# A change to a kernel

A Trainium2 kernel in raw Bass. Each change is traced through the code before it is run; then its result is given, and at the end why.

## The inputs

From the reference program:

~~~python
D_MODEL = 1024
BATCH = 1
SEQ = 512
DEPTH = 2
N_MIXERS = 3
N_A = len(range(0, DEPTH, N_MIXERS))
N_B = len(range(1, DEPTH, N_MIXERS))
N_C = len(range(2, DEPTH, N_MIXERS))
N_SUBLAYERS = 3
N_MOD = 3
CONV_WIDTH = 31
N_HEADS = 16
HEAD_DIM = D_MODEL // N_HEADS
Q_BLOCK = 128
POOL_WINDOWS = (2, 4, 8, 16)
POOL_GROUPS = len(POOL_WINDOWS)
POOL_GROUP_DIM = D_MODEL // POOL_GROUPS
D_FF = ((8 * D_MODEL // 3 + 127) // 128) * 128
EPS = 1e-6
kernel_name = "hybrid_conv_stickbreak_pool_macaron"
_drawn_inputs = setup_inputs
def setup_inputs(seed: int = 0) -> dict:
    key = jax.random.key(seed)
    ks = jax.random.split(key, 26)
    n = lambda k, shape, s: jax.random.normal(k, shape, jnp.float32) * s
    D, F, G = D_MODEL, D_FF, POOL_GROUP_DIM
    return {
        "x": n(ks[0], (BATCH, SEQ, D), 1.0),
        "c": n(ks[1], (BATCH, D), 1.0),
        "cond_w": n(ks[2], (D, D), D ** -0.5),
        "cond_b": n(ks[3], (D,), 0.02),
        "ada_w": n(ks[4], (DEPTH, D, N_SUBLAYERS * N_MOD * D), 0.1 * D ** -0.5),
        "ada_b": n(ks[5], (DEPTH, N_SUBLAYERS * N_MOD * D), 0.02),
        "norm_g": 1.0 + n(ks[6], (DEPTH, N_SUBLAYERS, D), 0.02),
        "ffn_w1": n(ks[7], (DEPTH, 2, D, F), D ** -0.5),
        "ffn_w3": n(ks[8], (DEPTH, 2, D, F), D ** -0.5),
        "ffn_w2": n(ks[9], (DEPTH, 2, F, D), F ** -0.5),
        "a_w_in": n(ks[10], (N_A, D, 2 * D), D ** -0.5),
        "a_b_in": n(ks[11], (N_A, 2 * D), 0.02),
        "a_dw": n(ks[12], (N_A, CONV_WIDTH, D), CONV_WIDTH ** -0.5),
        "a_dw_b": n(ks[13], (N_A, D), 0.02),
        "a_ln_g": 1.0 + n(ks[14], (N_A, D), 0.02),
        "a_ln_b": n(ks[15], (N_A, D), 0.02),
        "a_w_out": n(ks[16], (N_A, D, D), D ** -0.5),
        "a_b_out": n(ks[17], (N_A, D), 0.02),
        "b_w_qkv": n(ks[18], (N_B, D, 3 * D), D ** -0.5),
        "b_q_g": 1.0 + n(ks[19], (N_B, HEAD_DIM), 0.02),
        "b_k_g": 1.0 + n(ks[20], (N_B, HEAD_DIM), 0.02),
        "b_w_o": n(ks[21], (N_B, D, D), D ** -0.5),
        "p_w": n(ks[22], (N_C, POOL_GROUPS, G, G), G ** -0.5),
        "p_b": n(ks[23], (N_C, POOL_GROUPS, G), 0.02),
        "p_scale": 1.0 + n(ks[24], (N_C, D), 0.1),
    }
def setup_inputs(seed=0):
    import zlib
    import numpy as np
    out = dict(_drawn_inputs(seed))
    spreads = {}
    factors = {'cond_b': 8.0,
     'a_b_in': 4.394,
     'a_ln_g': 4.194,
     'a_ln_b': 4.71,
     'a_b_out': 2.816,
     'b_q_g': 8.0,
     'b_k_g': 22.63}
    for name, (base, spread) in spreads.items():
        noise = np.random.default_rng([zlib.crc32(name.encode()), seed]).standard_normal(out[name].shape)
        drawn = base * np.exp(spread * noise) if base else spread * noise
        out[name] = __import__('jax').numpy.asarray(drawn.astype(out[name].dtype))
    for name, factor in factors.items():
        out[name] = (out[name] * factor).astype(out[name].dtype)
    return out
~~~

## The kernel

This version passes the check below. Parts that the changes do not touch are left out, as marked.

~~~python
from contextlib import ExitStack
import numpy as np
import concourse.bass as bass
from concourse import mybir
F32 = mybir.dt.float32
F32R = mybir.dt.float32r
U32 = mybir.dt.uint32
ALU = mybir.AluOpType
ACT = mybir.ActivationFunctionType
P = 128
S = 512
D = 1024
F = 2816
KD = D // P
KF = F // P
HF = KF // 2
W = 31
PB = [5] * KD
TV = [W - 4 * b for b in PB]
PB_AT = [4 * sum(PB[:c]) for c in range(KD)]
PBM = max(PB)
PIVOT = 4
CENTRED = {5: (0, 1, 2), 6: (3, 4, 5), 7: (6,)}
HEADS = 16
HD = D // HEADS
EPS = 1e-6
EXP_LN_SET = 6
NEG = -1.0e30
SIGNLESS = 0x7FFFFFFF
SLAB = KD * 2 * P
DOWN = HF * P
GW = 512
NFFN = 4
PIECE = [slice(512, 1280), slice(0, 512)]
QL = S + (S - P) + P + (S - 2 * P)
N_UP = [0, 50, 88, 142]
N_DOWN = [n + KF for n in N_UP]
N_CONV = N_DOWN[0] + 2 * KD
N_OUT = N_CONV + KD
N_QKV = N_DOWN[2] + 2 * KD
N_WO = N_QKV + 12
assert N_UP[1] == N_OUT + 4 and N_UP[2] == N_DOWN[1] + 2 * KD and N_UP[3] == N_WO + 4
VEC = {}
# ... lines 44 to 48 left out
NVEC = _at
START_ROWS = [6, 6, 6, 7, 7, 7]
STEP0 = sum(START_ROWS)
Q_FFN = [6, 20, 31]
Q_BODIES = [11, 11, 7, 0]
N_SPLIT = [0, 10, 20]
Q_DOWN = 17
ENTRY = {1: 0, 3: 1, 4: 2, 5: 3, 6: 4}
FIRST = {1: N_CONV, 3: N_UP[1], 4: N_UP[2], 5: N_QKV, 6: N_UP[3]}
FFN_ENTRY = [None, 3, 4, 6]
MODS = {1: (0, 1), 3: (0, 2), 4: (1, 0), 5: (1, 1), 6: (1, 2)}
def trunk(nc, x_in, up_in, down_in, mix_in, ada_in, vec_in, dw_in, dwb_in, con_in, ind_in, sel_in, out):
    ctx = ExitStack()
    with ctx:
        def sb(name, shape, dt=F32):
            return ctx.enter_context(nc.sbuf_tensor(name, shape, dt))
        def sem(name):
            return ctx.enter_context(nc.semaphore(name))
        x = sb("x", [P, KD, S])
        act_tmp = sb("act_tmp", [P, 2, S])
        with nc.sbuf_tensor("sq_tmp", [P, 2, S], F32) as sq_tmp:
            pass
        parts = sb("parts", [P, 2, S], F32R)
        ss = sb("ss", [P, S])
        ada_acc = sb("ada_acc", [P, GW])
        acc_hi, acc_lo = parts[:, 0, :], parts[:, 1, :]
        fac_hi, fac_lo = parts[:, 0, :], parts[:, 1, :]
        ident = sb("ident", [P, P])
        ones = sb("ones", [P, P])
# ... lines 78 to 94 left out
        with ExitStack() as scope:
            def ov(name, shape, dt=F32):
                return scope.enter_context(nc.sbuf_tensor(name, shape, dt))
# ... lines 98 to 113 left out
            v_odd = ov("v_odd", [P, S])
            v_sum = ov("v_sum", [P, S])
            prod = ov("prod", [P, KD, S])
            u_blk = ov("u_blk", [P, 2, 4, S + PBM - 1])
            taps_w = ov("taps_w", [P, 2, 4 * PBM * 32])
            eye_blk = ov("eye_blk", [P, 32])
            dw = ov("dw", [P, KD, W])
            dw_blk = ov("dw_blk", [P, 4 * sum(PB)])
        with ExitStack() as scope:
            qk_s = ov("qk_s", [P, 2, 4, S], F32R)
            sp_hi = ov("sp_hi", [P, QL], F32R)
            ov("pad_c", [P, 3 * SLAB - 2 * 4 * S - QL])
            sp_abs = ov("sp_abs", [P, 2, QL])
            sp_lo = ov("sp_lo", [P, QL], F32R)
            a_f = ov("a_f", [P, 4, QL])
            qk = ov("qk", [P, 2 * KD, S])
            v_f = ov("v_f", [P, 4, D])
            con = ov("con", [P, 4, P], F32R)
        with ExitStack() as scope:
            ov("pad_e", [P, 4 * SLAB])
            e_hi = ov("e_hi", [P, KD, S], F32R)
            e_lo = ov("e_lo", [P, KD, S], F32R)
            ov("pad_f", [P, 2 * (KF - KD) * S - 2 * S])
            up_tmp = [ov(f"up_tmp{i}", [P, S])[:, :] for i in range(2)]
        with ExitStack() as scope:
            ov("pad_d", [P, 3 * SLAB])
            sel = ov("sel", [P, KD, P], F32R)
            y = ov("y", [P, 4, S])
            y_hi = ov("y_hi", [P, S], F32R)
            y_lo = ov("y_lo", [P, S], F32R)
            sel_f = ov("sel_f", [P, KD, P])
            con_f = ov("con_f", [P, 4, P])
            ind = ov("ind", [P, KD, 32])
            sq_qk = ov("sq_qk", [P, 2, S])
        ps = ctx.enter_context(nc.psum_tensor("ps", [P, 8, S], F32))
        pair = [[ps[:, 0, :], ps[:, 1, :]], [ps[:, 2, :], ps[:, 3, :]]]
        down_ps = [ps[:, 4, :], ps[:, 5, :]]
        row = ps[:, 6, :]
        ada_ps = ps[:, 7, 0:8]
        mean_row = ps[:, 7, :]
        pivot_row = ps[:, 6, :]
        ln_sq, ln_sum = ps[:, 4, 0:4], ps[:, 0, 0:4]
        pivot_ps = ps[:, 7, 0:4]
        pivot_col, off_sq = st[:, 24:28], st[:, 28:32]
        zps = ps[:, :, :].rearrange("p b s -> p (b s)")
# ... lines 159 to 169 left out
        slab_done = sem("slab_done")
# ... lines 171 to 221 left out
        tapw_done = sem("tapw_done")
        tapp_done = sem("tapp_done")
        v_done = sem("v_done")
        pad_done = sem("pad_done")
        vsum_step = sem("vsum_step")
        mean_done = sem("mean_done")
        vc_done = sem("vc_done")
        yact_done = sem("yact_done")
        conr_done = sem("conr_done")
        qk_done = sem("qk_done")
        qksq_done = sem("qksq_done")
        ind_done = sem("ind_done")
        yv_done = sem("yv_done")
        ysq_done = sem("ysq_done")
        yn_step = sem("yn_step")
        y_done = sem("y_done")
        bc_done = sem("bc_done")
        qkn_done = sem("qkn_done")
        vf_done = sem("vf_done")
        qg_done = sem("qg_done")
        qkhi_done = sem("qkhi_done")
        qklo_done = sem("qklo_done")
        z_done = sem("z_done")
# ... lines 245 to 255 left out
        def vcol(name, i, n=1):
            return vec[:, VEC[name] + i:VEC[name] + i + n]
        def mod(layer, sub, which, i=0, n=KD):
            at = ((layer * 3 + sub) * 3 + which) * KD + i
            return mods[:, at:at + n]
        def f32(ap):
            return ap.bitcast(F32)
        def z_of(t, p):
            base = 3 * S * (t % 2)
            return zps[:, base + PIECE[p].start:base + PIECE[p].stop]
        def spread_bank(b):
            return down_ps[b % 2] if b < KD or b >= 14 else ps[:, 6 + b % 2, :]
        def restack(queue, c, groups):
            queue.wait_ge(u_done, c + 1)
            if c >= 2:
                queue.wait_ge(tapp_done, c - 1)
            n = S + PB[c] - 1
            for g in groups:
                for j in range(4):
                    at = TV[c] + PB[c] * j
                    queue.dma_start(u_blk[32 * j:32 * j + 32, c % 2, g, 0:n],
                                    u[32 * g:32 * g + 32, c % 2, at:at + n]).then_inc(ublk_s[c % 2], 16)
        def h_parts(m):
            return 4 * m + (4 if m > 2 else 0)
        def h_odd_parts(m):
            return 4 * m - (4 if m > 2 else 0)
        def ss_steps(m):
            return 6 * m
        def entry(m):
            return (e_hi, e_lo) if m in (3, 6) else (h_hi, h_lo)
        shift_acc = act_tmp[:, 1, 0:2 * P]
        bias_ps = ps[:, 7, 16:18]
        def qk_square(c):
            return (sq_tmp if c % 4 >= 2 else sq_qk)[:, c % 2, :]
        def t_buf(c):
            return (sq_tmp if c % 4 >= 2 else act_tmp)[:, c % 2, :]
        @block.sync
        def _(sp):
            def load(n, src, cols=SLAB):
                if n >= 2:
                    sp.wait_ge(lo_done, n - 1)
                sp.dma_start(raw[n % 2][:, 0:cols], src).then_inc(raw_s[n % 2], 16)
            def load_ada(a):
                sp.wait_ge(ada_step, 4 * a + (STEP0 - 48))
                sp.dma_start(ada_raw[:, :, :].rearrange("p k n -> p (k n)"), ada_in[a, :, :]).then_inc(ada_s, 16)
            def up_loads(j, i, ada):
                for s in range(2):
                    sp.wait_ge(lo_done, N_UP[j] + 2 * i + s + 1)
                    sp.dma_start(raw[s][:, :], up_in[KF * j + 2 * i + 2 + s, :, :]).then_inc(raw_s[s], 16)
                    if ada:
                        load_ada(2 * (Q_FFN[j] + i) + s)
            def ffn_loads(j):
# ... lines 308 to 318 left out
                for lo_i, hi_i in ((1, 7), (7, KD)) if j == 0 else ((1, KD),):
                    with sp.Fori(lo_i, hi_i) as i:
                        for s in range(2):
                            sp.wait_ge(lo_done, N_DOWN[j] + 2 * i - 1 + s)
                            sp.dma_start(raw[s][:, 0:DOWN], down_in[2 * KD * j + 2 * i + s, :, :]) \
                                .then_inc(raw_s[s], 16)
                        if hi_i == 7:
                            load_ada(2 * Q_DOWN - 1 + i)
            sp.dma_start(vec[:, :], vec_in).then_inc(vec_s, 16)
            sp.dma_start(ident[:, :], con_in[:, 0, :]).then_inc(vec_s, 16)
            for a in range(12):
                g = a // 2 - 3
                if a >= 6:
                    sp.wait_ge(ada_step, sum(START_ROWS[:g]) + (START_ROWS[g] if a % 2 else 4))
                if a >= 6 and a % 2:
                    sp.wait_ge(start_pe, g + 1)
                sp.dma_start(stage[a % 6][:, :, :].rearrange("p k n -> p (k n)"), ada_in[a, :, :]) \
                    .then_inc(stage_s[a % 6], 16)
                if a == 5:
                    for i in range(2):
                        sp.dma_start(x[:, 4 * i:4 * i + 4, :], x_in[:, 4 * i:4 * i + 4, :]).then_inc(x_in_s[i], 16)
            for s in range(2):
                load(N_UP[0] + s, up_in[s, :, :])
            ffn_loads(0)
            for c in range(2):
                load(N_CONV + c, mix_in[c, :, :])
            sp.wait_ge(x_done, KD)
            sp.dma_start(dw[:, :, :], dw_in).then_inc(dw_s, 16)
            sp.dma_start(dw_blk[:, :], dwb_in).then_inc(dw_s, 16)
            for c in range(KD):
                load(N_CONV + c + 2, mix_in[c + 2, :, :])
# ... lines 350 to 357 left out
            ffn_loads(2)
            for s in range(12):
                load(N_QKV + s, mix_in[12 + s, :, :])
                if s == 1:
                    sp.wait_ge(x_done, 4 * KD)
                    sp.dma_start(con_f[:, :, :], con_in).then_inc(con_s, 16)
                    sp.dma_start(ind[:, :, :], ind_in).then_inc(con_s, 16)
                    sp.dma_start(sel_f[:, :, :], sel_in).then_inc(con_s, 16)
            load(N_WO, mix_in[24, :, :])
            sp.wait_ge(cum_done, 2 * HEADS)
            for i in range(1, 4):
                load(N_WO + i, mix_in[24 + i, :, :])
            for s in range(2):
                load(N_UP[3] + s, up_in[3 * KF + s, :, :])
            ffn_loads(3)
            for d in range(KD):
                sp.wait_ge(x_done, 5 * KD + d + 1)
                sp.dma_start(out[:, d, :], x[:, d, :]).then_inc(out_s, 16)
            sp.wait_ge(out_s, 16 * KD)
        @block.gpsimd
        def _(pool):
            pool.memset(eps_col, EPS).then_inc(ones_done, 1)
            pool.memset(ones[:, :], 1.0).then_inc(ones_done, 1)
            def squares(m, c):
                if c == 0 or c == KD - 1:
                    return
                pool.wait_ge(sq_done, KD * m + c + 1)
                if c > 1:
                    pool.wait_ge(ss_step, ss_steps(m) + c - 1)
                a = sq_tmp[:, 0, :] if c == 1 else ss[:, :]
                pool.tensor_tensor(ss[:, :], a, sq_tmp[:, c % 2, :], ALU.add).then_inc(ss_step, 1)
            def h_odds(m):
                for c in range(1, KD, 2):
                    pool.wait_ge(hhi_done, KD * m + c + 1)
                    pool.tensor_tensor(h_lo[:, c, :], t_buf(c), f32(h_hi[:, c, :]), ALU.subtract) \
                        .then_inc(h_odd_done, 1)
            def acc_lows(j, n):
                with pool.Fori(0, n) as i:
                    pool.wait_ge(acch_done, i + (N_SPLIT[j] + 1))
                    pool.tensor_tensor(acc_lo, ada_acc[:, :], f32(acc_hi), ALU.subtract).then_inc(accl_done, 1)
            for c in range(KD):
                squares(0, c)
# ... lines 400 to 404 left out
            def v_add(c):
                pool.wait_ge(v_done, c + 1)
                if c > 1:
                    pool.wait_ge(vsum_step, c - 1)
                if c == PIVOT:
                    pool.wait_ge(pivot_done, 1)
                a = v[:, 0, :] if c == 1 else v_sum[:, :]
                pool.tensor_tensor(v_sum[:, :], a, v[:, c, :], ALU.add).then_inc(vsum_step, 1)
            pool.wait_ge(eye_done, 4)
            pool.wait_ge(dw_s, 32)
            def tap_matrices(c):
                if c >= 2:
                    pool.wait_ge(tapp_done, c - 1)
                n = 4 * PB[c]
                pool.tensor_tensor(
                    taps_w[:, c % 2, 0:n * 32].rearrange("p (t m) -> p t m", t=n),
                    eye_blk[:, :].rearrange("p (t m) -> p t m", t=1).broadcast_to((P, n, 32)),
                    dw_blk[:, PB_AT[c]:PB_AT[c] + n].rearrange("p (t m) -> p t m", m=1).broadcast_to((P, n, 32)),
                    ALU.mult).then_inc(tapw_done, 1)
            def distance_add(c):
                pool.wait_ge(sq_done, KD * 2 + c + 1)
                if c > 1:
                    pool.wait_ge(ss_step, ss_steps(2) + c - 1)
                a = prod[:, 0, :] if c == 1 else ss[:, :]
                pool.tensor_tensor(ss[:, :], a, prod[:, c, :], ALU.add).then_inc(ss_step, 1)
            tap_matrices(0)
            for c in range(KD):
# ... lines 432 to 436 left out
                    if b >= 1:
                        distance_add(b)
            for m in range(3, 6):
                for c in range(KD):
                    squares(m, c)
                h_odds(m)
                if m < 5:
                    acc_lows(m - 2, min(Q_BODIES[m - 2], 10))
            def split_low(c):
                b = c % 2
                pool.wait_ge(qkhi_done, 2 * c + 1)
                pool.tensor_tensor(qk_s[:, b, 1, :], qk[:, c, :], f32(qk_s[:, b, 0, :]), ALU.subtract) \
                    .then_inc(qklo_done, 1)
                pool.wait_ge(qkhi_done, 2 * c + 2)
                pool.tensor_tensor(qk_s[:, b, 3, :], qk[:, KD + c, :], f32(qk_s[:, b, 2, :]), ALU.subtract) \
                    .then_inc(qklo_done, 1)
            for c in range(KD):
                split_low(c)
            for c in range(KD):
                squares(6, c)
            h_odds(6)
        @block.scalar
        def _(act):
            def hi(n, cols=SLAB):
                act.wait_ge(raw_s[n % 2], 16 * (n // 2 + 1))
                if n >= 2:
                    act.wait_ge(slab_done, n - 1)
                act.activation(wsp[n % 2][:, 0, 0:cols], raw[n % 2][:, 0:cols], ACT.Copy).then_inc(hi_done, 1)
            def square(m, c, src, ready, value):
                act.wait_ge(ready, value)
                if c >= 2:
                    act.wait_ge(ss_step, ss_steps(m) + max(1, c - 2))
                act.activation(sq_tmp[:, c % 2, :], src, ACT.Square).then_inc(sq_done, 1)
            def table():
                act.wait_ge(ones_done, 2)
                act.activation(st[:, 20:21], ones[:, 0:1], ACT.Sqrt)
            def root(m):
                if m == 2:
                    act.wait_ge(vec_step, 4 * m + 1)
                    act.activation(st[:, 4:8], st[:, 0:4], ACT.Sqrt).then_inc(sqrt_done, 1)
                    return
                act.wait_ge(stat_done, m + 1)
                act.activation(st[:, 4:8], row[:, 0:4], ACT.Sqrt, bias=eps_col, scale=1.0 / D) \
                    .then_inc(sqrt_done, 1)
            def entry_high(m, c):
                if c == 0:
                    act.wait_ge(gs_done, (m if m < 2 else m - 1) + 1)
                act.activation(entry(m)[0][:, c, :], x[:, c, :], ACT.Copy, scale=gs[:, c:c + 1]).then_inc(ehi_done, 1)
            def h_his(m, layer, sub):
                for c in range(KD):
                    act.wait_ge(t_done, KD * m + c + 1)
                    if m and entry(m)[0] is h_hi:
                        if c < KD - 1:
                            act.wait_ge(e_used, (KD - 1) * ENTRY[m] + c + 1)
                        else:
                            act.wait_ge(slab_done, FIRST[m] + 1)
                    shift = mod(layer, sub, 0, c, 1)
                    if c % 2:
# ... lines 495 to 499 left out
            def up_step(j, i, s, split=True, ada=False, first=None):
# ... lines 501 to 510 left out
                else:
                    act.wait_ge(slab_done, n + 1)
                    act.activation(tmp, pair[s][0], ACT.Silu).then_inc(silu_done, 1)
                act.wait_ge(g_full, KF * j + 2 * i + s + 1)
# ... lines 515 to 560 left out
            def distance(c):
                act.wait_ge(cen_done, c + 1)
                act.activation(prod[:, c, :], prod[:, c, :], ACT.Square).then_inc(sq_done, 1)
# ... lines 564 to 594 left out
            def out_steps(n0, m, nxt):
                for i in range(4):
                    if i < 2:
                        hi(n0 + i + 2)
                    elif i == 2:
                        hi(nxt)
                    for d in (2 * i, 2 * i + 1):
                        square(m, d, x[:, d, :], x_done, KD * (m - 2) + d + 1)
                        entry_high(m, d)
                hi(nxt + 1)
# ... lines 605 to 614 left out
            def y_root(g):
                act.wait_ge(yv_done, g + 1)
                act.activation(y[:, 1, :], y[:, 0, :], ACT.Sqrt).then_inc(ysq_done, 1)
# ... lines 618 to 636 left out
            def o_high(c):
                act.wait_ge(av_done, c + 1)
                act.activation(h_hi[:, c, :], ps[:, 6 + c % 2, :], ACT.Copy).then_inc(ohi_done, 1)
            def weights(t, p):
                act.wait_ge(cum_done, 2 * t + p + 1)
                if t >= 4 and p == 0:
                    act.wait_ge(av_done, t // 2 - 1)
                act.activation(a_f[:, t % 4, PIECE[p]], z_of(t, p), ACT.Exp).then_inc(a_done, 1)
# ... lines 645 to 676 left out
        def _(dve):
            def lo(n, cols=SLAB):
                dve.wait_ge(hi_done, n + 1)
                dve.tensor_tensor(wsp[n % 2][:, 1, 0:cols], raw[n % 2][:, 0:cols], f32(wsp[n % 2][:, 0, 0:cols]), ALU.subtract) \
                    .then_inc(lo_done, 1)
            def ada_half(q, s, buf, acc, rows=4):
                for k in range(rows):
                    a = (sum(START_ROWS[:q]) if isinstance(q, int) and q < 6 else 8 * q + (STEP0 - 48)) + 4 * s + k
                    col = 4 * s + k
                    w = e_col[:, col:col + 1] if not isinstance(q, int) or q >= 2 else vcol("c", col)
                    if s == 0 and k == 0:
                        dve.tensor_scalar(acc, buf[:, k, :], w, None, ALU.mult).then_inc(ada_step, 1)
                    else:
                        dve.wait_ge(ada_step, a)
                        dve.scalar_tensor_tensor(out=acc, in0=buf[:, k, :], scalar=w, in1=acc, op0=ALU.mult,
                                                 op1=ALU.add).then_inc(ada_step, 1)
            def ada_take(q):
                dve.wait_ge(ada_sum, q + 1)
                if isinstance(q, int) and q < 2:
                    dst, b = e_pre[:, 4 * q:4 * q + 4], vcol("cond_b", 4 * q, 4)
                else:
                    dst = mods[:, :].rearrange("p (g n) -> p g n", n=4)[:, q - 2, :]
                    b = vcol("ada_b", 0, 144).rearrange("p (g n) -> p g n", n=4)[:, q - 2, :]
                dve.tensor_tensor(dst, ada_ps.rearrange("p (n b) -> p n b", b=2)[:, :, 0], b, ALU.add).then_inc(mod_done, 1)
            def centre(c):
                dve.scalar_tensor_tensor(out=v[:, c, :], in0=mean_row, scalar=-1.0 / D, in1=v[:, c, :], op0=ALU.mult,
                                         op1=ALU.add).then_inc(vc_done, 1)
# ... lines 704 to 735 left out
            def gains(m, layer, sub):
                dve.wait_ge(mod_done, 2 + 18 * layer + 6 * sub + 4)
                dve.scalar_tensor_tensor(out=gs[:, :], in0=mod(layer, sub, 1), scalar=1.0,
                                         in1=vcol("norm_g", (3 * layer + sub) * KD, KD), op0=ALU.add,
                                         op1=ALU.mult).then_inc(gs_done, 1)
            def entry_low(m, c):
                dve.wait_ge(ehi_done, KD * ENTRY[m] + c + 1)
                e = entry(m)
                dve.scalar_tensor_tensor(out=e[1][:, c, :], in0=x[:, c, :], scalar=gs[:, c:c + 1],
                                         in1=f32(e[0][:, c, :]), op0=ALU.mult, op1=ALU.subtract).then_inc(elo_done, 1)
            def shift_sums(m):
                n = FIRST[m]
                dve.wait_ge(raw_s[0], 16 * (n // 2 + 1))
                for k in range(KD):
                    src, w = raw[0][:, 2 * k * P:2 * (k + 1) * P], mod(*MODS[m], 0, k, 1)
                    if k == 0:
                        dve.tensor_scalar(shift_acc, src, w, None, ALU.mult).then_inc(shift_step, 1)
                    else:
                        dve.wait_ge(shift_step, KD * ENTRY[m] + k)
                        dve.scalar_tensor_tensor(out=shift_acc, in0=src, scalar=w, in1=shift_acc, op0=ALU.mult,
                                                 op1=ALU.add).then_inc(shift_step, 1)
            def keep_bias(m):
                dve.wait_ge(bias_sum, ENTRY[m] + 1)
                if m == 1:
                    for b in range(2):
                        dve.tensor_tensor(b0[:, b:b + 1], bias_ps[:, b:b + 1], vcol("b_in", KD * b), ALU.add) \
                            .then_inc(bias_done, 1)
                    dve.drain().then_inc(bias_done, 1)
                else:
                    dve.tensor_copy(b0[:, :], bias_ps).then_inc(bias_done, 1)
            def first_factor(m, dst, src):
                if src is pair[0][0] or src is pair[0][1]:
                    dve.wait_ge(slab_done, FIRST[m] + 1)
                dve.wait_ge(fac_kept, ENTRY[m] + 1)
                return dve.tensor_tensor(dst, src, ss[:, :], ALU.mult)
# ... lines 771 to 793 left out
            def gate(layer, sub, k, factor_):
                dve.wait_ge(mod_done, 2 + 18 * layer + 6 * sub + 6)
                dve.tensor_scalar(gt[:, :], mod(layer, sub, 2), 1.0, factor_, ALU.add, ALU.mult).then_inc(gate_done, 1)
                dve.wait_ge(gate_done, k)
            def x_add(d, src):
                dve.scalar_tensor_tensor(out=x[:, d, :], in0=src, scalar=gt[:, d:d + 1], in1=x[:, d, :],
                                         op0=ALU.mult, op1=ALU.add).then_inc(x_done, 1)
# ... lines 801 to 906 left out
            def tap_steps(c, t):
                return sum(TV[:c]) - c + t - 1
# ... lines 909 to 922 left out
            def combine(c):
                dve.wait_ge(tapp_done, c + 1)
                dve.wait_ge(vodd_done, c + 1)
                dve.tensor_tensor(v[:, c, :], v[:, c, :], down_ps[c % 2], ALU.add).then_inc(v_done, 1)
            def from_pivot(c):
                dve.wait_ge(pivot_done, 1)
                dve.wait_ge(v_done, c + 1)
                dve.scalar_tensor_tensor(out=prod[:, c, :], in0=pivot_row, scalar=-1.0 / (PIVOT * P), in1=v[:, c, :],
                                         op0=ALU.mult, op1=ALU.add).then_inc(cen_done, 1)
# ... lines 932 to 999 left out
            for i in range(4):
# ... lines 1001 to 1005 left out
                for b in range(2):
                    if b == 0 and i >= 1:
                        dve.wait_ge(half_done, i)
                    else:
                        dve.wait_ge(slab_done, N_OUT + i + 1)
                    x_add(2 * i + b, pair[i % 2][b])
                    if i or b:
# ... lines 1013 to 1019 left out
            dve.wait_ge(con_s, 48)
            dve.tensor_scalar(q_gain, vcol("qk_g", 0), HD ** -0.5, None, ALU.mult).then_inc(qg_done, 1)
            dve.wait_ge(qg_done, 1)
            dve.tensor_copy(con[:, :, :], con_f[:, :, :]).then_inc(conr_done, 1)
            dve.tensor_copy(sel[:, :, :], sel_f[:, :, :]).then_inc(conr_done, 1)
            def head_factors(g):
                dve.wait_ge(ind_done, 2 * (g + 1))
                dve.tensor_scalar(y[:, 0, :], ps[:, 6 + g, :], 1.0 / HD, EPS, ALU.mult, ALU.add).then_inc(yv_done, 1)
                dve.wait_ge(ysq_done, g + 1)
                dve.reciprocal(y[:, 2, :], y[:, 1, :]).then_inc(yn_step, 1)
# ... lines 1030 to 1038 left out
                if g == 1:
                    dve.wait_ge(bc_done, KD)
                dve.tensor_copy(y_hi[:, :], y[:, 3, :]).then_inc(y_done, 1)
                dve.wait_ge(y_done, 2 * g + 1)
                dve.tensor_tensor(y_lo[:, :], y[:, 3, :], f32(y_hi[:, :]), ALU.subtract).then_inc(y_done, 1)
            def normalise(b):
                dve.wait_ge(bc_done, b + 1)
                dve.scalar_tensor_tensor(out=qk[:, b, :], in0=qk[:, b, :], scalar=vcol("qk_g", 1) if b >= KD else q_gain,
                                         in1=spread_bank(b), op0=ALU.mult, op1=ALU.mult).then_inc(qkn_done, 1)
            for s in range(12):
                n = N_QKV + s
                if s < 8:
                    dve.wait_ge(slab_done, n + 1)
                if s == 0:
                    for b in range(2):
                        first_factor(5, qk[:, b, :], pair[0][b]).then_inc(u0_done, 1)
                        dve.wait_ge(u0_done, 2 * ENTRY[5] + b + 1)
                        dve.tensor_scalar(qk[:, b, :], qk[:, b, :], b0[:, b:b + 1], None, ALU.add).then_inc(qk_done, 1)
                elif s < 8:
                    for b in range(2):
                        dve.tensor_copy(qk[:, 2 * s + b, :], pair[s % 2][b]).then_inc(qk_done, 1)
                if s < 11:
                    lo(n + 2)
                if s == 4:
                    head_factors(0)
                if s == 8:
                    head_factors(1)
                if s >= 5:
                    for b in range(2 * (s - 5), 2 * (s - 5) + 2):
                        normalise(b)
            def split_qk(c):
                b = c % 2
                if c >= 2:
                    dve.wait_ge(z_done, 4 * c - 4)
                if c <= 1:
                    dve.wait_ge(qkn_done, (KD + 1, 2 * KD)[c])
                dve.tensor_copy(qk_s[:, b, 0, :], qk[:, c, :]).then_inc(qkhi_done, 1)
                dve.tensor_copy(qk_s[:, b, 2, :], qk[:, KD + c, :]).then_inc(qkhi_done, 1)
            def magnitude(t):
                dve.wait_ge(z_done, 2 * t + 2)
                dve.tensor_scalar(sp_abs[:, t % 2, PIECE[1]].bitcast(U32), z_of(t, 1).bitcast(U32), SIGNLESS, None,
                                  ALU.bitwise_and).then_inc(abs_done, 1)
            def softplus(t, p):
                w = sp_abs[:, t % 2, PIECE[p]]
                dve.wait_ge(ln_step, 5 * t + 2 * p + 3)
                dve.scalar_tensor_tensor(out=w, in0=z_of(t, p), scalar=0.0, in1=w, op0=ALU.max, op1=ALU.add) \
                    .then_inc(sp_done, 1)
                dve.wait_ge(sp_done, 2 * t + p + 1)
                if t >= 1:
                    dve.wait_ge(cum_done, 2 * t)
                dve.tensor_copy(sp_hi[:, PIECE[p]], w).then_inc(sphi_done, 1)
                dve.wait_ge(sphi_done, 2 * t + p + 1)
                dve.tensor_tensor(sp_lo[:, PIECE[p]], w, f32(sp_hi[:, PIECE[p]]), ALU.subtract).then_inc(splo_done, 1)
            def o_low(c):
                dve.wait_ge(ohi_done, c + 1)
                dve.tensor_tensor(h_lo[:, c, :], ps[:, 6 + c % 2, :], f32(h_hi[:, c, :]), ALU.subtract) \
                    .then_inc(o_done, 1)
            split_qk(0)
            normalise(14)
            normalise(15)
            for t in range(HEADS):
                magnitude(t)
                softplus(t, 0)
                softplus(t, 1)
                if t % 2 == 0 and t // 2 + 1 < KD:
                    split_qk(t // 2 + 1)
                if t % 2 and t >= 3:
                    o_low((t - 3) // 2)
            lo(N_WO + 1)
            o_low(KD - 1)
            gate(1, 1, 5, 1.0)
            gains(6, 1, 2)
            for i in range(4):
                if i < 2:
                    lo(N_WO + i + 2)
# ... lines 1114 to 1116 left out
                for b in range(2):
                    if b == 0 and i >= 1:
                        dve.wait_ge(half_done, 3 + i)
                    else:
                        dve.wait_ge(slab_done, N_WO + i + 1)
                    x_add(2 * i + b, pair[i % 2][b])
                    if i or b:
# ... lines 1124 to 1128 left out
        def _(pe):
            def triple(dst, a_hi_, a_lo_, b_hi_, b_lo_, start, stop):
                pe.matmul(dst, a_hi_, b_hi_, start=start, stop=False, skip_group_check=True)
                pe.matmul(dst, a_hi_, b_lo_, start=False, stop=False, skip_group_check=True)
                return pe.matmul(dst, a_lo_, b_hi_, start=False, stop=stop, skip_group_check=True)
# ... lines 1134 to 1177 left out
            def bias_sums(m):
                pe.wait_ge(shift_step, KD * (ENTRY[m] + 1))
                if m in (1, 4):
                    pe.wait_ge(mod_done, (Q_DOWN + 2 if m == 1 else Q_FFN[1] + 10) + 1)
                for b in range(2):
                    last = pe.matmul(bias_ps[:, b:b + 1], shift_acc[:, b * P:(b + 1) * P], ones[:, 0:1], start=True,
                                     stop=True, skip_group_check=True)
                last.then_inc(bias_sum, 1)
            def two_chunks_in_turn(slot, banks):
                w = wsp[slot]
                for b in range(2):
                    for k in range(KD):
                        at = slice((2 * k + b) * P, (2 * k + b + 1) * P)
                        last = triple(banks[b], w[:, 0, at], w[:, 1, at], h_hi[:, k, :], h_lo[:, k, :],
                                      k == 0, k == KD - 1)
                    last.then_inc((half_done, slab_done)[b], 1)
            def stats(m):
                sums(m)
                spread(m)
            def sums(m):
                def add(src, first, sem_):
                    for c in range(4):
                        last = pe.matmul(row[:, c:c + 1], src[:, c * P:(c + 1) * P], ones[:, 0:1],
                                         start=(first and c == 0), stop=not first, skip_group_check=True)
                    if sem_ is not None:
                        last.then_inc(sem_, 1)
                pe.wait_ge(ss_step, ss_steps(m) + 6)
                add(ss, True, None)
                pe.wait_ge(sq_done, KD * m + KD)
                add(sq_tmp[:, 1, :], False, stat_done)
            def spread(m):
                pe.wait_ge(rdiag_done, 2 * m + 1)
                pe.matmul(row, ones_r[:, :], fac_hi, start=True, stop=False)
                pe.wait_ge(rdiag_done, 2 * m + 2)
                pe.matmul(row, ones_r[:, :], fac_lo, start=False, stop=True).then_inc(row_done, 1)
            def ada_reduce(q, acc):
                pe.wait_ge(ada_step, 8 * q + (STEP0 - 40))
                for c in range(4):
                    last = pe.matmul(ada_ps[:, 2 * c:2 * c + 1], acc[:, c * P:(c + 1) * P], ones[:, 0:1], start=True, stop=True)
                last.then_inc(ada_sum, 1)
            def ada_reduce_split(n):
                pe.wait_ge(accl_done, n)
                for c in range(4):
                    at = slice(c * P, (c + 1) * P)
                    pe.matmul(ada_ps[:, 2 * c:2 * c + 2], acc_hi[:, at], ones_r[:, 0:2], start=True, stop=False)
                    last = pe.matmul(ada_ps[:, 2 * c:2 * c + 2], acc_lo[:, at], ones_r[:, 0:2], start=False, stop=True)
                last.then_inc(ada_sum, 1)
# ... lines 1225 to 1244 left out
            def up_step(j, i, s, m, ada):
                pe.wait_ge(lo_done, N_UP[j] + 2 * i + s + 1)
                reduce_ = (lambda: ada_reduce_split(N_SPLIT[j] + i)) if ada and s == 1 else None
                two_chunks(s, pair[s], m, reduce_).then_inc(slab_done, 1)
# ... lines 1249 to 1288 left out
            def conv_in(c):
                pe.wait_ge(lo_done, N_CONV + c + 1)
                if c >= 2:
                    pe.wait_ge(u_done, c - 1)
                if c == 0:
                    first_slab(1).then_inc(slab_done, 1)
                    return
                two_chunks(c % 2, pair[c % 2], 1 if c == 1 else None, pivot if c == PIVOT + 1 else None, 4) \
                    .then_inc(slab_done, 1)
            def token_sums(dst, src, start, stop):
                for b in range(4):
                    last = pe.matmul(dst[:, b:b + 1], src[:, b * P:(b + 1) * P], ones[:, 0:1],
                                     start=(start and b == 0), stop=stop, skip_group_check=True)
                return last
            def pivot():
                pe.wait_ge(vsum_step, PIVOT - 1)
                pe.matmul(pivot_row, ones[:, :], v_sum[:, :], start=True, stop=True)
                token_sums(pivot_ps, v_sum, True, True).then_inc(pivot_done, 1)
            def conv_taps(c):
                pe.wait_ge(tapw_done, c + 1)
                pe.wait_ge(ublk_s[c % 2], 256 * (c // 2 + 1))
                if c >= 2:
                    pe.wait_ge(v_done, c - 1)
                for t in range(PB[c]):
                    for g in range(4):
                        at = (g * PB[c] + t) * 32
                        last = pe.matmul(ps[32 * g:32 * g + 32, 4 + c % 2, :], taps_w[:, c % 2, at:at + 32],
                                         u_blk[:, c % 2, g, t:t + S], start=(t == 0), stop=(t == PB[c] - 1),
                                         skip_group_check=True)
                last.then_inc(tapp_done, 1)
# ... lines 1319 to 1335 left out
            for i in range(4):
# ... lines 1337 to 1339 left out
                if i == 0:
                    two_chunks(0, pair[0], 2).then_inc(slab_done, 1)
                else:
                    two_chunks_in_turn(i % 2, pair[i % 2])
            ffn(1, 3)
            ffn(2, 4)
            def head_sums(g):
                pe.wait_ge(con_s, 48)
                pe.wait_ge(qksq_done, 4 * g + 4)
                for j in range(4):
                    last = pe.matmul(ps[32 * j:32 * j + 32, 6 + g // 2, :], ind[:, (4 * g + j) % KD, :],
                                     qk_square(j), start=(g % 2 == 0), stop=(g % 2 == 1), skip_group_check=True)
                last.then_inc(ind_done, 1)
            def head_spread(b):
                pe.wait_ge(y_done, 2 * (b // KD) + 2)
                if 2 <= b < 14:
                    pe.wait_ge(qkn_done, b - 1)
                w = sel[:, b % KD, :]
                pe.matmul(spread_bank(b), w, y_hi[:, :], start=True, stop=False)
                pe.matmul(spread_bank(b), w, y_lo[:, :], start=False, stop=True).then_inc(bc_done, 1)
            for s in range(12):
                n = N_QKV + s
                pe.wait_ge(lo_done, n + 1)
                if s == 0:
                    first_slab(5).then_inc(slab_done, 1)
                elif s < 8:
                    two_chunks(s % 2, pair[s % 2], 5 if s == 1 else None).then_inc(slab_done, 1)
                else:
                    if s >= 10:
                        pe.wait_ge(vf_done, 2 * (s - 9))
                    w = wsp[s % 2]
                    for c in range(4):
                        dst = pair[s % 2][c // 2][:, 256 * (c % 2):256 * (c % 2) + 256]
                        for k in range(KD):
                            at = slice(2 * P * k, 2 * P * (k + 1))
                            cols = slice(P * c, P * (c + 1))
                            last = triple(dst, h_hi[:, k, cols], h_lo[:, k, cols], w[:, 0, at], w[:, 1, at],
                                          k == 0, k == KD - 1)
                    last.then_inc(slab_done, 1)
                if s in (2, 4, 6, 8):
                    head_sums(s // 2 - 1)
                if s >= 5:
                    for b in range(2 * (s - 5), 2 * (s - 5) + 2):
                        head_spread(b)
            at_key = [0, S, 2 * S, 2 * S - P]
            def span(base, c, q0):
                return slice(base + at_key[c] + q0 - P * c, base + at_key[c] + S - P * c)
            def logits(t, p):
                base = 3 * S * (t % 2)
                blocks = ((1, 3, 2), (0,))[p]
                c2, half = t // 2, t % 2
                rows = slice(HD * half, HD * half + HD)
                pe.wait_ge(qklo_done, 2 * c2 + 2)
                if t == 1:
                    pe.wait_ge(qkn_done, 2 * KD)
                if t == 0:
                    pe.wait_ge(conr_done, 2)
                    pe.wait_ge(vf_done, 8)
                if t >= 2:
                    pe.wait_ge(a_done, 2 * (t - 2) + p + 1)
                for c in blocks:
                    pe.matmul(zps[:, base + at_key[c]:base + at_key[c] + P], con[:, 0, :], con[:, 1, :],
                              start=(c != 3), stop=False, skip_group_check=True)
                for c in blocks:
                    keys = slice(P * c, P * (c + 1))
                    seen = slice(P * c, S)
                    last = triple(zps[:, span(base, c, P * c)], qk_s[rows, c2 % 2, 2, keys],
                                  qk_s[rows, c2 % 2, 3, keys], qk_s[rows, c2 % 2, 0, seen],
                                  qk_s[rows, c2 % 2, 1, seen], False, False)
                last.then_inc(z_done, 1)
            def suffix(t, p):
                base = 3 * S * (t % 2)
                blocks = ((1, 2, 3), (0,))[p]
                for part in (sp_hi, sp_lo):
                    pe.wait_ge(sphi_done if part is sp_hi else splo_done, 2 * t + p + 1)
                    for c in blocks:
                        for later in range(c, 4):
                            last = pe.matmul(zps[:, span(base, c, P * later)],
                                             con[:, 2 if later == c else 3, :],
                                             part[:, span(0, later, P * later)],
                                             start=False, stop=(part is sp_lo), skip_group_check=True)
                last.then_inc(cum_done, 1)
            def values(c2):
                pe.wait_ge(a_done, 4 * c2 + 4)
                if c2 >= 2:
                    pe.wait_ge(o_done, c2 - 1)
                for c in range(4):
                    for half in range(2):
                        cols = slice(P * c2 + HD * half, P * c2 + HD * (half + 1))
                        last = pe.matmul(ps[HD * half:HD * half + HD, 6 + c2 % 2, P * c:S], v_f[:, c, cols],
                                         a_f[:, (2 * c2 + half) % 4, span(0, c, P * c)], start=(c == 0), stop=(c == 3),
                                         skip_group_check=True)
                last.then_inc(av_done, 1)
            head_spread(14)
            head_spread(15)
            for p in range(2):
                logits(0, p)
            for t in range(HEADS):
                for p in range(2):
                    if t + 1 < HEADS:
                        logits(t + 1, p)
                    suffix(t, p)
                if t % 2 == 0 and t >= 2:
                    values(t // 2 - 1)
            pe.wait_ge(lo_done, N_WO + 1)
            pe.wait_ge(a_done, 2 * (HEADS - 1))
            for k in range(KD):
                if k == KD - 1:
                    values(KD - 1)
                pe.wait_ge(o_done, k + 1)
                for b in range(2):
                    at = slice((2 * k + b) * P, (2 * k + b + 1) * P)
                    last = triple(pair[0][b], wsp[0][:, 0, at], wsp[0][:, 1, at], h_hi[:, k, :], h_lo[:, k, :],
                                  k == 0, k == KD - 1)
            last.then_inc(slab_done, 1)
            for i in range(1, 4):
                pe.wait_ge(lo_done, N_WO + i + 1)
# ... lines 1457 to 1460 left out
def kernel(**inputs):
# ... lines 1462 to 1464 left out
    def cols(v):
        return np.ascontiguousarray(v.reshape(-1, P).T)
    def slabs(w, rows, width):
        w = w.reshape(-1, w.shape[-2] // (rows * P), rows, P, w.shape[-1] // width, width)
        return w.transpose(0, 4, 1, 3, 2, 5).reshape(-1, P, rows * width)
# ... lines 1470 to 1486 left out
    con = np.stack([np.eye(P), np.where(i[:, None] >= i[None, :], NEG, 0.0),
                    np.where(i[:, None] >= i[None, :], -1.0, 0.0), -np.ones((P, P))], axis=1)
# ... lines 1489 to 1496 left out
    for name, v in (("x_t", x_t), ("up", up), ("down", down), ("mix", mix), ("ada", ada), ("vec", vec), ("dw", dw), ("dw_blk", dw_blk),
# ... lines 1498 to 1500 left out
        args.append(nc.dram_tensor(name + "_d", v.shape, F32, kind="ExternalInput").ap())
    out = nc.dram_tensor("out_t", (P, KD, S), F32, kind="ExternalOutput").ap()
# ... lines 1503 to 1507 left out
~~~

## The check

Each version is built for the chip and then run in the instruction-level simulator with its race detector on. The run must end, and the outputs must be finite and agree with the reference within bounds. A version can fail by a data race, a semaphore race, a deadlock, NaN or inf, wrong values, a read of memory that it has not written, or a refusal by the build. The simulator fills memory that was never written with NaN and refuses most reads of bytes that still belong to an earlier tile.

## Change 1, to the kernel above

~~~diff
--- before.py
+++ after.py
@@ -65,6 +65,8 @@
         def sem(name):
             return ctx.enter_context(nc.semaphore(name))
         x = sb("x", [P, KD, S])
+        with nc.sbuf_tensor("stk0", [P, 6, S], F32R) as stk0:
+            pass
         act_tmp = sb("act_tmp", [P, 2, S])
         with nc.sbuf_tensor("sq_tmp", [P, 2, S], F32) as sq_tmp:
             pass
@@ -120,15 +122,16 @@
             dw = ov("dw", [P, KD, W])
             dw_blk = ov("dw_blk", [P, 4 * sum(PB)])
         with ExitStack() as scope:
-            qk_s = ov("qk_s", [P, 2, 4, S], F32R)
+            stk1 = ov("stk1", [P, 6, S], F32R)
             sp_hi = ov("sp_hi", [P, QL], F32R)
-            ov("pad_c", [P, 3 * SLAB - 2 * 4 * S - QL])
+            ov("pad_c", [P, 3 * SLAB - 6 * S - QL])
             sp_abs = ov("sp_abs", [P, 2, QL])
             sp_lo = ov("sp_lo", [P, QL], F32R)
             a_f = ov("a_f", [P, 4, QL])
             qk = ov("qk", [P, 2 * KD, S])
             v_f = ov("v_f", [P, 4, D])
             con = ov("con", [P, 4, P], F32R)
+            parted = ov("parted", [P, 4, S], F32R)
         with ExitStack() as scope:
             ov("pad_e", [P, 4 * SLAB])
             e_hi = ov("e_hi", [P, KD, S], F32R)
@@ -145,6 +148,8 @@
             con_f = ov("con_f", [P, 4, P])
             ind = ov("ind", [P, KD, 32])
             sq_qk = ov("sq_qk", [P, 2, S])
+        stk = [stk0, stk1]
+        K_HI, K_LO, Q_HI, Q_LO = range(4)
         ps = ctx.enter_context(nc.psum_tensor("ps", [P, 8, S], F32))
         pair = [[ps[:, 0, :], ps[:, 1, :]], [ps[:, 2, :], ps[:, 3, :]]]
         down_ps = [ps[:, 4, :], ps[:, 5, :]]
@@ -228,6 +233,7 @@
         vc_done = sem("vc_done")
         yact_done = sem("yact_done")
         conr_done = sem("conr_done")
+        stk_s = [sem("stk0_in"), sem("stk1_in")]
         qk_done = sem("qk_done")
         qksq_done = sem("qksq_done")
         ind_done = sem("ind_done")
@@ -364,6 +370,21 @@
                     sp.dma_start(ind[:, :, :], ind_in).then_inc(con_s, 16)
                     sp.dma_start(sel_f[:, :, :], sel_in).then_inc(con_s, 16)
             load(N_WO, mix_in[24, :, :])
+            top, low = slice(0, HD), slice(HD, P)
+            for c in range(KD):
+                at, s_in = stk[c % 2], stk_s[c % 2]
+                if c >= 2:
+                    sp.wait_ge(z_done, 4 * c - 4)
+                sp.wait_ge(qkhi_done, 2 * c + 1)
+                sp.dma_start(at[top, 0, :], parted[top, K_HI, :]).then_inc(s_in, 16)
+                sp.dma_start(at[low, 1, :], parted[low, K_HI, :]).then_inc(s_in, 16)
+                sp.wait_ge(qklo_done, 2 * c + 1)
+                sp.dma_start(at[low, 0, :], parted[top, K_LO, :]).then_inc(s_in, 16)
+                sp.dma_start(at[top, 1, :], parted[low, K_LO, :]).then_inc(s_in, 16)
+                sp.wait_ge(qklo_done, 2 * c + 2)
+                for half, rows in enumerate((top, low)):
+                    for to in (top, low):
+                        sp.dma_start(at[to, 2 + 2 * half:4 + 2 * half, :], parted[rows, Q_HI:Q_LO + 1, :]).then_inc(s_in, 16)
             sp.wait_ge(cum_done, 2 * HEADS)
             for i in range(1, 4):
                 load(N_WO + i, mix_in[24 + i, :, :])
@@ -443,13 +464,10 @@
                 if m < 5:
                     acc_lows(m - 2, min(Q_BODIES[m - 2], 10))
             def split_low(c):
-                b = c % 2
-                pool.wait_ge(qkhi_done, 2 * c + 1)
-                pool.tensor_tensor(qk_s[:, b, 1, :], qk[:, c, :], f32(qk_s[:, b, 0, :]), ALU.subtract) \
-                    .then_inc(qklo_done, 1)
-                pool.wait_ge(qkhi_done, 2 * c + 2)
-                pool.tensor_tensor(qk_s[:, b, 3, :], qk[:, KD + c, :], f32(qk_s[:, b, 2, :]), ALU.subtract) \
-                    .then_inc(qklo_done, 1)
+                for k in range(2):
+                    pool.wait_ge(qkhi_done, 2 * c + k + 1)
+                    pool.tensor_tensor(parted[:, (K_LO, Q_LO)[k], :], qk[:, (KD + c, c)[k], :],
+                                       f32(parted[:, (K_HI, Q_HI)[k], :]), ALU.subtract).then_inc(qklo_done, 1)
             for c in range(KD):
                 split_low(c)
             for c in range(KD):
@@ -1045,6 +1063,12 @@
                 dve.wait_ge(bc_done, b + 1)
                 dve.scalar_tensor_tensor(out=qk[:, b, :], in0=qk[:, b, :], scalar=vcol("qk_g", 1) if b >= KD else q_gain,
                                          in1=spread_bank(b), op0=ALU.mult, op1=ALU.mult).then_inc(qkn_done, 1)
+            def split_qk(c):
+                dve.wait_ge(qkn_done, KD + c + 1 if c < 2 else 2 * KD)
+                if c >= 1:
+                    dve.wait_ge(stk_s[(c - 1) % 2], 128 * ((c - 1) // 2 + 1))
+                dve.tensor_copy(parted[:, K_HI, :], qk[:, KD + c, :]).then_inc(qkhi_done, 1)
+                dve.tensor_copy(parted[:, Q_HI, :], qk[:, c, :]).then_inc(qkhi_done, 1)
             for s in range(12):
                 n = N_QKV + s
                 if s < 8:
@@ -1066,14 +1090,8 @@
                 if s >= 5:
                     for b in range(2 * (s - 5), 2 * (s - 5) + 2):
                         normalise(b)
-            def split_qk(c):
-                b = c % 2
-                if c >= 2:
-                    dve.wait_ge(z_done, 4 * c - 4)
-                if c <= 1:
-                    dve.wait_ge(qkn_done, (KD + 1, 2 * KD)[c])
-                dve.tensor_copy(qk_s[:, b, 0, :], qk[:, c, :]).then_inc(qkhi_done, 1)
-                dve.tensor_copy(qk_s[:, b, 2, :], qk[:, KD + c, :]).then_inc(qkhi_done, 1)
+                if s in (9, 10):
+                    split_qk(s - 9)
             def magnitude(t):
                 dve.wait_ge(z_done, 2 * t + 2)
                 dve.tensor_scalar(sp_abs[:, t % 2, PIECE[1]].bitcast(U32), z_of(t, 1).bitcast(U32), SIGNLESS, None,
@@ -1093,15 +1111,14 @@
                 dve.wait_ge(ohi_done, c + 1)
                 dve.tensor_tensor(h_lo[:, c, :], ps[:, 6 + c % 2, :], f32(h_hi[:, c, :]), ALU.subtract) \
                     .then_inc(o_done, 1)
-            split_qk(0)
             normalise(14)
             normalise(15)
             for t in range(HEADS):
                 magnitude(t)
                 softplus(t, 0)
                 softplus(t, 1)
-                if t % 2 == 0 and t // 2 + 1 < KD:
-                    split_qk(t // 2 + 1)
+                if t % 2 and (t + 3) // 2 < KD:
+                    split_qk((t + 3) // 2)
                 if t % 2 and t >= 3:
                     o_low((t - 3) // 2)
             lo(N_WO + 1)
@@ -1388,8 +1405,8 @@
                 base = 3 * S * (t % 2)
                 blocks = ((1, 3, 2), (0,))[p]
                 c2, half = t // 2, t % 2
-                rows = slice(HD * half, HD * half + HD)
-                pe.wait_ge(qklo_done, 2 * c2 + 2)
+                at = stk[c2 % 2]
+                pe.wait_ge(stk_s[c2 % 2], 128 * (c2 // 2 + 1))
                 if t == 1:
                     pe.wait_ge(qkn_done, 2 * KD)
                 if t == 0:
@@ -1403,9 +1420,10 @@
                 for c in blocks:
                     keys = slice(P * c, P * (c + 1))
                     seen = slice(P * c, S)
-                    last = triple(zps[:, span(base, c, P * c)], qk_s[rows, c2 % 2, 2, keys],
-                                  qk_s[rows, c2 % 2, 3, keys], qk_s[rows, c2 % 2, 0, seen],
-                                  qk_s[rows, c2 % 2, 1, seen], False, False)
+                    for part in range(2):
+                        last = pe.matmul(zps[:, span(base, c, P * c)], at[:, half, keys],
+                                         at[:, 2 + 2 * half + part, seen], start=False, stop=False,
+                                         skip_group_check=True)
                 last.then_inc(z_done, 1)
             def suffix(t, p):
                 base = 3 * S * (t % 2)
@@ -1430,6 +1448,11 @@
                                          a_f[:, (2 * c2 + half) % 4, span(0, c, P * c)], start=(c == 0), stop=(c == 3),
                                          skip_group_check=True)
                 last.then_inc(av_done, 1)
+            def keep_clock(n):
+                pe.wait_ge(qkn_done, 2 * KD - 2)
+                for _ in range(n):
+                    pe.matmul(ps[:, 7, :], con[:, 0, :], con[:, :, :].rearrange("p c n -> p (c n)"), start=True,
+                              stop=True, skip_group_check=True)
             head_spread(14)
             head_spread(15)
             for p in range(2):
@@ -1438,6 +1461,8 @@
                 for p in range(2):
                     if t + 1 < HEADS:
                         logits(t + 1, p)
+                    if t == 0 and p == 0:
+                        keep_clock(10)
                     suffix(t, p)
                 if t % 2 == 0 and t >= 2:
                     values(t // 2 - 1)
~~~

### Trace

1. Hunks in order.
- `stk0` [P,6,S] F32R is opened after `x` and closed at once, so later tensors share its bytes.
- `qk_s` gives way to `stk1` [P,6,S]. `pad_c` is resized, `sp_hi` moves down, and `parted` [P,4,S] is added after `con`.
- New names `stk`, `K_HI..Q_LO` and semaphores `stk_s[0..1]` appear.
- Sync gets eight SBUF-to-SBUF DMAs for each c in 0..7.
- Pool `split_low` works in `parted`.
- DVE `split_qk` works in `parted`. It runs at s=9, s=10 and then at odd t.
- PE `logits` makes two full-row matmuls per block in place of three half-row ones. `keep_clock(10)` writes bank 7.

2. Product. For head 0, slot 0 holds K_hi in rows 0..63 and K_lo in rows 64..127. Slots 2 and 3 hold Q_hi and Q_lo repeated in both row halves. The two matmuls give hi·hi + lo·hi and hi·lo + lo·lo. For head 1, slot 1 has K_lo on top and K_hi below, and slots 4 and 5 carry head 1's Q. K comes from `qk[:, KD + c]` and Q from `qk[:, c]`, in both the copies and the subtractions. The algebra is right. Every row of the six slots is written: two DMAs fill slot 0, two fill slot 1, and four fill slots 2..5.

3. Counts. Eight DMAs of 16 make 128 per c. c=0 and c=2 take `stk_s[0]` to 128 and 256. `logits` waits `128 * (c2 // 2 + 1)`: t=0 needs 128, t=4 needs 256, t=15 needs 512 on `stk_s[1]`. Could increments of c+2 fill c's wait? Sync holds c+2 behind `z_done` 4(c+2)-4, which counts all logits of c's two heads. It also waits `qkhi_done` 2(c+2)+1, which follows DVE's wait for c+1, itself after its wait for c. Both waiters have passed, so the counts are sound.

4. Reuse of `parted`. `split_qk(c)` waits for all 128 increments of c-1, and the DMAs of the low parts follow `qklo_done`, so Pool's reads are finished as well. `qkn_done` asks for 9 at c=0, 10 at c=1 and 16 from c=2. Before t=0, `normalise(14)` and `normalise(15)` supply 16. No cycle appears: at t=1 DVE prepares c=2, which needs `z_done` 4 (logits of t=0 and t=1, issued before suffix(1)); at t=11 it prepares c=7, while PE needs c=7 from logits(14), issued at t=13.

5. `stk0` bytes. 6·512 = 3072 floats cover `act_tmp` 1024, `parts` (with `sq_tmp`) 1024, `ss` 512 and `ada_acc` 512, exactly. Is `sq_tmp` still read by `head_sums(3)`? That runs at s=8. `split_qk(0)` follows `normalise(9)`, which waits `bc_done` 10, given by PE at s=9. The Trainium skill's TensorE page says matmuls start and complete in program order, so the read is over. `ss` is read at s=0, with `u0_done` waited. Mixer 6's `square` needs `x_done` after the W_O matmuls, later than every stk0 read. This overlay closes.

6. Space. The attention scope was 6144 + 2560 + 1280 + 5120 + 8192 + 4096 + 512 = 27904 floats, and becomes 29952 with `parted`. The FFN scope is 8192 + 4096 + 4096 + 13312 + 1024 = 30720, which stays larger. `pad_c` is 6144 - 3072 - 1280 = 1792, positive. No growth of the peak follows from the printed scopes.

7. `stk1` bytes: which live tensor lies there? The declarations of `raw` and `wsp` are in the omitted parts, so their place can only be inferred. The scope used during QKV starts with `pad_d` of 3·SLAB, and attention packs `stk1`, `sp_hi` and padding into the same 3·SLAB. Three slabs are `raw[1]` (one) plus `wsp[1]` (two). The fourth slab of `pad_e` fits `ada_raw` (2048 floats), idle by then. Sync loads N_WO = 138 (slot 0) before attention, but holds 139 (slot 1) behind `sp.wait_ge(cum_done, 2 * HEADS)`. That matches attention buffers lying over slot 1.

8. The sizes support this. `x` 4096, temporaries 3072, h parts 8192, both `wsp` 8192, both `raw` 4096 and `ident`/`ones` 256 make 27904 floats, taking the omitted shapes from their uses. Outside a 30720-float scope that would be 58624 floats, about 229 KiB, above the roughly 208 KiB usable in the Trainium skill's SBUF page. With slot 1 inside the scope, 52480 floats remain, 205 KiB. With `raw[1]` first or last, `stk1` at 0..3071 still reaches at least 1024 floats of `wsp[1]`, which is contiguous over 4096.

9. When is `wsp[1]` last read? By PE at s=11: `w = wsp[s % 2]`, then 4·8 triples with `w[:, 0, at]` and `w[:, 1, at]`. The removed `split_qk(0)` stood after the whole DVE loop. There `normalise(12)` and `normalise(13)` wait `bc_done` 13 and 14, which PE gives only after the s=11 matmuls. So the old placement carried the order without a wait of its own.

10. New placement. At s=10 DVE runs `normalise(10)` and `normalise(11)` (`bc_done` 12), then `split_qk(1)`. PE gives `bc_done` 12 at the end of its s=10, before any s=11 matmul. `split_qk(1)` waits `qkn_done` 10 and `stk_s[0]` 128, neither depending on s=11. Sync at c=1 waits `qkhi_done` 3, `qklo_done` 3 and `qklo_done` 4, with no `z_done` wait since c<2, and writes `stk1`.

11. Could another wait bring in s=11? `lo(N_WO)` at s=10 waits `hi_done` 139. Scalar's `hi(138)` waits `slab_done` 137, which is slab 136, s=10. Slab 137 (s=11) is not included. PE at s=11 additionally waits `vf_done` 4, which can only delay its reads. The DMA writes into `stk1` and the s=11 reads of `wsp[1]` are therefore unordered, and the DMAs naturally fall while those 96 matmuls run.

12. Remaining places. `keep_clock` waits `qkn_done` 14, so the bank 7 readers up to b=13 are finished; b=14 and 15 use banks 4 and 5. `con` is ready through `conr_done` 2 in `logits(0, 0)`. The first `values` that writes bank 7 comes later on the same PE. `sp_hi` at its new offset is first written after `z_done`, so after s=11.

13. Forecast. The first fault expected is an SBUF race: Sync's c=1 DMAs into `stk1` against PE's s=11 reads of `wsp[1]`. It rests on the inferred slot 1 overlay, which pads, byte sums and the `cum_done` wait all support. Should the overlay lie otherwise, counts and algebra hold and the version would pass.

Verdict before the run: it fails with a data race (chance of passing: 23 in 100).

### Result

The version was refused by the build.

~~~text
ValueError: only gpsimd can initiate dmas that cast (dtypes that differ, or float32r to float32r), but attempted to cast in_=AP(tensor=SBTensorHandle(name='parted', shape=VecI64([128, 4, 512]), dtype=dt.float32r, base_partition=0, manual_sbuf_range=None, manual_base_name=None, donated_from=None), offset=0, ap=[[2048, 64], [1, 512]], const_val=None, runtime_checks=(), dep_tracking_offset=None) to out=AP(tensor=SBTensorHandle(name='stk0', shape=VecI64([128, 6, 512]), dtype=dt.float32r, base_partition=0, manual_sbuf_range=None, manual_base_name=None, donated_from=None), offset=0, ap=[[3072, 64], [1, 512]], const_val=None, runtime_checks=(), dep_tracking_offset=None)
  line 1528, in kernel: trunk(nc, *args, out)
  line 298, in trunk: @block.sync
  line 379, in _: sp.dma_start(at[top, 0, :], parted[top, K_HI, :]).then_inc(s_in, 16)
~~~

## Trying a fix

The message names `in_` as `parted` and `out` as `stk0`, both float32r, at Sync's first stacking DMA. A float32r-to-float32r transfer counts as a cast, and only gpsimd may issue one. The change declares `stk0`, `stk1` and `parted` as F32R and issues all eight DMAs per c from `sp`, so the other seven share the slip. The DMAs need the Pool queue; float32r then stays the declared type of the bytes `logits` feeds to PE, which a plain F32 view would not keep. Pool already finishes the low parts, so the loop fits after `split_low(c)`. Steps 9 to 11 show a second fault: c=1 writes `stk1`, likely over `wsp[1]`, before PE's s=11 reads end. Slab N_QKV + 11 is complete at `slab_done` 138, which is N_WO.

~~~diff
--- before.py
+++ after.py
@@ -371,19 +371,4 @@
                     sp.dma_start(sel_f[:, :, :], sel_in).then_inc(con_s, 16)
             load(N_WO, mix_in[24, :, :])
-            top, low = slice(0, HD), slice(HD, P)
-            for c in range(KD):
-                at, s_in = stk[c % 2], stk_s[c % 2]
-                if c >= 2:
-                    sp.wait_ge(z_done, 4 * c - 4)
-                sp.wait_ge(qkhi_done, 2 * c + 1)
-                sp.dma_start(at[top, 0, :], parted[top, K_HI, :]).then_inc(s_in, 16)
-                sp.dma_start(at[low, 1, :], parted[low, K_HI, :]).then_inc(s_in, 16)
-                sp.wait_ge(qklo_done, 2 * c + 1)
-                sp.dma_start(at[low, 0, :], parted[top, K_LO, :]).then_inc(s_in, 16)
-                sp.dma_start(at[top, 1, :], parted[low, K_LO, :]).then_inc(s_in, 16)
-                sp.wait_ge(qklo_done, 2 * c + 2)
-                for half, rows in enumerate((top, low)):
-                    for to in (top, low):
-                        sp.dma_start(at[to, 2 + 2 * half:4 + 2 * half, :], parted[rows, Q_HI:Q_LO + 1, :]).then_inc(s_in, 16)
             sp.wait_ge(cum_done, 2 * HEADS)
             for i in range(1, 4):
@@ -469,6 +454,20 @@
                     pool.tensor_tensor(parted[:, (K_LO, Q_LO)[k], :], qk[:, (KD + c, c)[k], :],
                                        f32(parted[:, (K_HI, Q_HI)[k], :]), ALU.subtract).then_inc(qklo_done, 1)
+            top, low = slice(0, HD), slice(HD, P)
             for c in range(KD):
                 split_low(c)
+                at, s_in = stk[c % 2], stk_s[c % 2]
+                if c == 1:
+                    pool.wait_ge(slab_done, N_WO)
+                if c >= 2:
+                    pool.wait_ge(z_done, 4 * c - 4)
+                pool.wait_ge(qklo_done, 2 * c + 2)
+                pool.dma_start(at[top, 0, :], parted[top, K_HI, :]).then_inc(s_in, 16)
+                pool.dma_start(at[low, 1, :], parted[low, K_HI, :]).then_inc(s_in, 16)
+                pool.dma_start(at[low, 0, :], parted[top, K_LO, :]).then_inc(s_in, 16)
+                pool.dma_start(at[top, 1, :], parted[low, K_LO, :]).then_inc(s_in, 16)
+                for half, rows in enumerate((top, low)):
+                    for to in (top, low):
+                        pool.dma_start(at[to, 2 + 2 * half:4 + 2 * half, :], parted[rows, Q_HI:Q_LO + 1, :]).then_inc(s_in, 16)
             for c in range(KD):
                 squares(6, c)
~~~

All eight DMAs now start from gpsimd, and c=1 waits for the s=11 matmuls. The counts stay at 128 per c. No cycle appears: slab 137 does not depend on `stk1`, and DVE first waits for c=1 at t=1. The risks are a further build rule on float32r transfers, scratch space for gpsimd descriptors, and a left-out reader under `stk0` or `stk1`. The printed order covers the readers that are visible. Chance of passing: 66 in 100.

The patched version passed the check.

The run confirms that the build accepts these DMAs from gpsimd and that the version passes; it was not run on a chip. The patch cures the refusal, but "need the Pool queue" is too strong: by the message's rule, `f32` views on both sides would be no cast on Sync and would leave the tensors declared float32r. It gives up starting the high-part DMAs before Pool's subtractions. The `slab_done` wait guesses at left-out buffers and was not tested alone.

## Why change 1 failed

The rule that decides the case is the builder's own, and the Trainium skill's DMA page agrees: a float32r source is read as float32, so a float32r destination always casts, and casting belongs to GpSimd's queue. Before the change no DMA touched these operands: DVE and Pool wrote `qk_s` directly with compute instructions, and PE read it there.

The ordering of the first writes into `stk1` after the s=11 matmuls has no part in the message. If `stk1` lies over `wsp[1]`, those writes need a wait that covers PE's last read. The old `split_qk(0)` had that order from `normalise(13)`. The fault is likely but was not run, since the build stopped earlier.

On a chip. The build refuses this version, so no program exists and nothing reaches a chip.

The trace in hindsight. No step examined the dtype of the new DMA operands. Step 1 recorded `stk0` as F32R but gave only the shape of `parted`, and step 3 only counted: "Eight DMAs of 16 make 128 per c". The trace took the DMAs as legal on Sync without checking them. The DMA page's line on a float32r source, read against `@block.sync`, would have shown the refusal. The kernel hints at it too: `con` and `sel` are F32R, yet Sync loads `con_f` and `sel_f`, and DVE makes the F32R tensors with `tensor_copy`.

Steps 9 to 11 hold on the printed waits: `split_qk(1)` needs `bc_done` 12 at most, and `hi(138)` needs `slab_done` 137. The overlay in steps 7 and 8 stays an inference. The patched version orders those writes with `slab_done` at N_WO, but its pass does not show that the race existed.

Step 13 ranked the race first although a build refusal precedes any run. Its fallback, that the version would pass should the overlay lie otherwise, is false: the build refuses the DMAs wherever the buffers lie.

Step 12 holds for bank 7: b=13 is the last normalisation that reads it, and `qkn_done` 14 covers that.

To carry over. When a change adds a DMA on the Sync or Scalar queue, check the dtype of both operands: dtypes that differ, and float32r to float32r, count as a cast that only GpSimd may issue, so for float32r equal declared dtypes do not make it a plain copy.
